# A change to a kernel

A Trainium2 kernel in Tile. Each change is traced through the code before it is run; then its result is given, and at the end why.

## The inputs

From the reference program:

~~~python
D_MODEL = 1024
BATCH = 1
SEQ = 512
DEPTH = 2
CHUNK = 64
N_A_LAYERS = DEPTH // 2
N_B_LAYERS = DEPTH - N_A_LAYERS
EPS = 1e-6
MA_HEADS = 8
MA_QK = 64
MA_V = D_MODEL // MA_HEADS
MA_CONV = 4
MA_QK_COLS = 2 * MA_HEADS * MA_QK
MA_PROJ = MA_QK_COLS + 2 * D_MODEL + 2 * MA_HEADS
SB_HEADS = 16
SB_DIM = D_MODEL // SB_HEADS
SB_BLOCK = 128
PEER_HEADS = 8
PEER_NKEYS = 128
PEER_EXPERTS = PEER_NKEYS * PEER_NKEYS
PEER_QDIM = 256
PEER_TOPK = 16
PEER_BLOCK = 128
kernel_name = 'hybrid_mlstm_stickbreaking_peer'
_drawn_inputs = setup_inputs
def setup_inputs(seed: int = 0) -> dict:
    key = jax.random.key(seed)
    ks = jax.random.split(key, 24)
    f32 = jnp.float32
    d = D_MODEL
    def nrm(k, shape, scale):
        return jax.random.normal(k, shape, f32) * scale
    def gain(k, shape):
        return 1.0 + 0.02 * jax.random.normal(k, shape, f32)
    if_base = jnp.concatenate([jnp.zeros((MA_HEADS,), f32), jnp.linspace(3.0, 6.0, MA_HEADS, dtype=f32)])
    return {
        'x': nrm(ks[0], (BATCH, SEQ, d), 1.0),
        'c': nrm(ks[1], (BATCH, d), 1.0),
        'ada_w': nrm(ks[2], (DEPTH, d, 6 * d), 0.5 * d ** -0.5),
        'ada_b': nrm(ks[3], (DEPTH, 6 * d), 0.01),
        'norm_mix_g': gain(ks[4], (DEPTH, d)),
        'norm_ffn_g': gain(ks[5], (DEPTH, d)),
        'ma_w_in': nrm(ks[6], (N_A_LAYERS, d, MA_PROJ), d ** -0.5),
        'ma_conv_w': nrm(ks[7], (N_A_LAYERS, MA_CONV, MA_QK_COLS), MA_CONV ** -0.5),
        'ma_b_if': if_base + nrm(ks[8], (N_A_LAYERS, 2 * MA_HEADS), 0.1),
        'ma_hnorm_g': gain(ks[9], (N_A_LAYERS, MA_HEADS, MA_V)),
        'ma_w_out': nrm(ks[10], (N_A_LAYERS, d, d), d ** -0.5),
        'kv_ada_w': nrm(ks[11], (d, 2 * d), 0.5 * d ** -0.5),
        'kv_ada_b': nrm(ks[12], (2 * d,), 0.01),
        'kv_norm_g': gain(ks[13], (d,)),
        'kv_w': nrm(ks[14], (d, 2 * d), d ** -0.5),
        'k_norm_g': gain(ks[15], (SB_DIM,)),
        'sb_w_q': nrm(ks[16], (N_B_LAYERS, d, d), d ** -0.5),
        'sb_q_norm_g': gain(ks[17], (N_B_LAYERS, SB_DIM)),
        'sb_w_out': nrm(ks[18], (N_B_LAYERS, d, d), d ** -0.5),
        'peer_w_q': nrm(ks[19], (DEPTH, d, PEER_HEADS * PEER_QDIM), d ** -0.5),
        'peer_sub_keys': nrm(ks[20], (DEPTH, 2, PEER_NKEYS, PEER_QDIM // 2), (PEER_QDIM // 2) ** -0.5),
        'peer_u': nrm(ks[21], (DEPTH, PEER_EXPERTS, d), d ** -0.5),
        'peer_v': nrm(ks[22], (DEPTH, PEER_EXPERTS, d), PEER_HEADS ** -0.5),
    }
def setup_inputs(seed=0):
    import zlib
    import numpy as np
    out = dict(_drawn_inputs(seed))
    spreads = {}
    factors = {'ada_b': 3.67,
     'norm_mix_g': 7.136,
     'norm_ffn_g': 4.581,
     'ma_hnorm_g': 8.0,
     'kv_ada_b': 8.0,
     'kv_norm_g': 8.0,
     'k_norm_g': 8.0,
     'sb_q_norm_g': 8.0}
    for name, (base, spread) in spreads.items():
        noise = np.random.default_rng([zlib.crc32(name.encode()), seed]).standard_normal(out[name].shape)
        drawn = base * np.exp(spread * noise) if base else spread * noise
        out[name] = __import__('jax').numpy.asarray(drawn.astype(out[name].dtype))
    for name, factor in factors.items():
        out[name] = (out[name] * factor).astype(out[name].dtype)
    return out
~~~

## The kernel

This version passes the check below. Parts that the changes do not touch are left out, as marked.

~~~python
from contextlib import ExitStack
import concourse.bass as bass
import concourse.tile as tile
from concourse import mybir
from concourse.masks import make_identity
F32 = mybir.dt.float32
F32R = mybir.dt.float32r
F16 = mybir.dt.float16
I32 = mybir.dt.int32
U32 = mybir.dt.uint32
AF = mybir.ActivationFunctionType
OP = mybir.AluOpType
AX = mybir.AxisListType
PSUM = bass.MemoryType.PSUM
DRAM = bass.MemoryType.DRAM
D = 1024
T = 512
KD = D // 128
EPS = 1e-6
NA = 128
LAYERS = 2
NGT = 1
ND = T - 128 * NGT
T0 = T - ND
NSUB = ND // 32
KPRE = 56
UROUTE = 230
UCHUNK = 22
RCHUNK = 2.2
KSB = 12
GSTEP = (6, 5, 4, 3, 2)
HLB = 4
CHUNK = 8
ROWS8 = ((0, 0), (0, 8), (1, 0), (2, 0))
NB4 = 13
NCAND = 8 * len(ROWS8) + 4 * NB4
GSCALE = 16384.0
MAGIC = 12582912.0
NEG = -3.0e38
TAP = None
def body(tc, nc, A, ctx):
    V, S, G, PE = nc.vector, nc.scalar, nc.gpsimd, nc.tensor
    const = ctx.enter_context(tc.tile_pool(name="const", bufs=1))
    xp = ctx.enter_context(tc.tile_pool(name="xp", bufs=1))
    wp = ctx.enter_context(tc.tile_pool(name="wp", bufs=3))
    dram = ctx.enter_context(tc.tile_pool(name="dram", bufs=1, space=DRAM))
    psA = ctx.enter_context(tc.tile_pool(name="psA", bufs=2, space=PSUM))
    def pp():
        return psA.tile([128, 512], F32, name="pp")
    cc = const.tile([128, KD], F32, name="cc")
    nc.sync.dma_start(cc, A["c"])
    csil = const.tile([128, KD], F32, name="csil")
    S.activation(csil, cc, AF.Silu)
    adab = const.tile([128, 14, KD], F32, name="adab")
    nc.sync.dma_start(adab[:, 0:12], A["ada_b"])
    nc.sync.dma_start(adab[:, 12:14], A["kv_ada_b"])
    mod = const.tile([128, 14, KD], F32, name="mod")
    gn = const.tile([128, 5, KD], F32, name="gn")
    nc.sync.dma_start(gn, A["gains"])
    geff = const.tile([128, 5, KD], F32, name="geff")
    ones = const.tile([128, 128], F32, name="ones")
    V.memset(ones, 1.0)
    eps = const.tile([128, 1], F32, name="eps")
    V.memset(eps, EPS)
    rt = const.tile([128, 4], F32, name="rt")
    scrap = const.tile([128, 1], F32, name="scrap")
    ident = const.tile([128, 128], F32, name="ident")
    make_identity(nc, ident)
    x = [xp.tile([128, T], F32, name=f"x{k}") for k in range(KD)]
    def hpair(pool):
        return [[pool.tile([128, T], F32R, name=f"h{a}{k}", bufs=1) for k in range(KD)] for a in "hl"]
    background = []
    def tick(n):
        for _ in range(min(n, len(background))):
            background.pop(0)()
    def split(hi, lo, src, eng):
        S.copy(hi, src)
        eng.tensor_tensor(lo, src, hi.bitcast(F32), op=OP.subtract)
    def wload(ap, eng):
        raw = wp.tile([128, 1024], F32, name="wraw")
        nc.sync.dma_start(raw, ap)
        hi = wp.tile([128, 1024], F32R, name="whi", bufs=HLB)
        lo = wp.tile([128, 1024], F32R, name="wlo", bufs=HLB)
        split(hi, lo, raw, eng)
        return hi, lo
    def proj(ps, w, h, t0=0):
        (hi, lo), (hh, hl) = w, h
        n = 0
        for k in range(KD):
            ws = slice(k * 128, (k + 1) * 128)
            for a, b in ((hi, hh), (hi, hl), (lo, hh)):
                PE.matmul(ps, a[:, ws], b[k][:, t0:T], start=n == 0, stop=n == 3 * KD - 1)
                n += 1
    def proj_v(ap, vt, pool, h, ticks=0):
        hh, hl = h
        for half in range(2):
            pv = [pool.tile([128, 512], F32, name=f"pv{t}", bufs=1) for t in range(4)]
            for kk in range(4):
                hi, lo = wload(ap[half, kk], G)
                tick(ticks)
                for k2 in range(2):
                    k = 2 * kk + k2
                    ws = slice(k2 * 512, (k2 + 1) * 512)
                    for t in range(4):
                        ts = slice(t * 128, (t + 1) * 128)
                        for i, (a, b) in enumerate(((hh, hi), (hh, lo), (hl, hi))):
                            PE.matmul(pv[t], a[k][:, ts], b[:, ws], start=k == 0 and i == 0, stop=k == KD - 1 and i == 2)
            for t in range(4):
                S.copy(vt[t][:, half * 512:(half + 1) * 512], pv[t])
    def ada(j, ap, pool, ring=None, flush=False):
        def start():
            acc[j] = pool.tile([128, 1024], F32, name="acc", bufs=2)
        def part(k):
            raw = ring[k % len(ring)] if ring else pool.tile([128, 1024], F32, name="araw", bufs=2)
            nc.sync.dma_start(raw, ap[k])
            if k == 0:
                V.tensor_scalar(acc[j], raw, csil[:, 0:1], None, op0=OP.mult)
            else:
                V.scalar_tensor_tensor(acc[j], raw, csil[:, k:k + 1], acc[j], op0=OP.mult, op1=OP.add)
        def end():
            ps = pp()
            for k in range(KD):
                PE.matmul(ps[:, k:k + 1], acc[j][:, k * 128:(k + 1) * 128], ones[:, 0:1], start=True, stop=True)
            V.tensor_tensor(mod[:, j], ps[:, 0:KD], adab[:, j], op=OP.add)
            if j in scale_of:
                gain(scale_of[j], j)
        def step(k):
            def run():
                if k == 0:
                    start()
                part(k)
                if k == KD - 1:
                    ends.append(end)
                if ends and (k == 3 or k == KD - 1 and flush):
                    ends.pop(0)()
            return run
        return [step(k) for k in range(KD)]
    acc, sums, ends = {}, {}, []
    scale_of = {1: 0, 4: 1, 7: 2, 10: 3, 13: 4}
    def gain(i, j):
        V.scalar_tensor_tensor(geff[:, i], mod[:, j], 1.0, gn[:, i], op0=OP.add, op1=OP.mult)
    def square(ss, k, pool, eng=None):
        if k == 0 and eng:
            sums[0] = pool.tile([128, T], F32, name="sqs", bufs=1)
            S.activation(sums[0], x[k], AF.Square)
            return
        sq = pool.tile([128, T], F32, name="sq", bufs=2)
        S.activation(sq, x[k], AF.Square)
        if eng and k < KD - 2:
            eng.tensor_tensor(sums[0], sums[0], sq, op=OP.add)
            return
        for a in ([sums[0]] if eng and k == KD - 2 else []) + [sq]:
            for t in range(4):
                PE.matmul(ss[:, t:t + 1], a[:, t * 128:(t + 1) * 128], ones[:, 0:1],
                          start=t == 0 and a is (sums[0] if eng else sq) and k == (KD - 2 if eng else 0),
                          stop=k == KD - 1 and t == 3)
    def sqrt_ahead():
        S.activation(scrap, eps, AF.Sqrt)
    def rstd(ss, pin=False):
        S.activation(rt, ss[:, 0:4], AF.Sqrt, bias=eps, scale=1.0 / D)
        r = V.reciprocal(rt, rt)
        if pin:
            tc.keep_in_program_order(r)
    def across(pool):
        pr = pp()
        for t in range(4):
            PE.matmul(pr[:, t * 128:(t + 1) * 128], rt[:, t:t + 1].to_broadcast([128, 128]), ident, start=True, stop=True)
        rr = pool.tile([128, T], F32, name="rr", bufs=1)
        V.tensor_copy(rr, pr)
        return rr
    def in_order():
        return tc.manual_schedule(engines={nc.vector.engine, nc.scalar.engine, nc.gpsimd.engine})
    def scaled(i, k, xa):
        S.activation(xa[k], x[k], AF.Copy, scale=geff[:, i, k:k + 1])
    def modulate(h, rr, i, xa, j, pool):
        for k in range(KD):
            u = pool.tile([128, T], F32, name="u", bufs=3)
            if k % 2:
                G.tensor_tensor(u, xa[k], rr, op=OP.mult)
            else:
                V.scalar_tensor_tensor(u, x[k], geff[:, i, k:k + 1], rr, op0=OP.mult, op1=OP.mult)
            sh = mod[:, j, k:k + 1]
            S.activation(h[0][k], u, AF.Identity, bias=sh)
            V.scalar_tensor_tensor(h[1][k], u, sh, h[0][k].bitcast(F32), op0=OP.add, op1=OP.subtract)
    def ada_of(l, j, pool, ring=None, flush=False):
        return ada(l * 6 + j, A["ada_w"][l, j], pool, ring, flush)
    def residual(e, ps, j):
        V.scalar_tensor_tensor(x[e], ps, mod[:, j, e:e + 1], x[e], op0=OP.mult, op1=OP.add)
    def out_proj(ap, j, h, pool, ticks=0):
        with tc.tile_pool(name="ss", bufs=1, space=PSUM) as sp:
            ss = sp.tile([128, 512], F32, name="ss")
# ... lines 192 to 201 left out
    def mlstm():
        with ExitStack() as st:
            keep = st.enter_context(tc.tile_pool(name="ml", bufs=1))
            s1 = st.enter_context(ExitStack())
            hin = s1.enter_context(tc.tile_pool(name="mlh", bufs=1))
            qk = [keep.tile([128, T], F32, name=f"qk{e}") for e in range(8)]
            vt = [keep.tile([128, D], F32, name=f"vt{t}") for t in range(4)]
            hx = hpair(hin)
            ahead = []
            with tc.tile_pool(name="nrm", bufs=1) as nrm:
                ss = pp()
                for k in range(KD):
                    square(ss, k, nrm)
                ms = ExitStack()
                ms.enter_context(tc.manual_schedule(engines={nc.tensor.engine, nc.vector.engine, nc.sync.engine}))
                for f in ada_of(0, 1, keep, vt):
                    f()
                rstd(ss)
                rr = across(nrm)
                for k in range(KD):
                    G.tensor_tensor(qk[k], x[k], rr, op=OP.mult)
                steps = ada_of(0, 0, keep, vt, True)
                for f in steps[:4]:
                    f()
                for k in range(KD):
                    S.activation(qk[k], qk[k], AF.Copy, scale=geff[:, 0, k:k + 1])
                for f in steps[4:]:
                    f()
                ahead += [wload(A["w_gate"], G), wload(A["w_qk"][0], G), wload(A["w_qk"][1], G)]
                for k in range(KD):
                    sh = mod[:, 0, k:k + 1]
                    S.activation(hx[0][k], qk[k], AF.Identity, bias=sh)
                    V.scalar_tensor_tensor(hx[1][k], qk[k], sh, hx[0][k].bitcast(F32), op0=OP.add, op1=OP.subtract)
                ms.close()
            for j in range(2, 6):
                background.extend(ada_of(0, j, keep))
            for j in range(2):
                background.extend(ada_of(1, j, keep))
            for j in range(2):
                background.extend(ada(12 + j, A["kv_ada_w"][j], keep, flush=j == 1))
            oc = keep.tile([128, 80], F32, name="oc")
            V.memset(oc, 0.0)
            V.memset(oc[:, 40:41], 1.0)
            cw = keep.tile([128, 8, 4], F32, name="cw")
            nc.sync.dma_start(cw, A["conv"])
            hg = keep.tile([128, 8], F32, name="hg")
            nc.sync.dma_start(hg, A["hnorm"])
            bif = keep.tile([8, 2], F32, name="bif")
            nc.sync.dma_start(bif, A["b_if"])
            sel = keep.tile([8, 8, 128], F32, name="sel")
            for h in range(8):
                V.tensor_copy(sel[:, h], ident[0:8, h:h + 1].to_broadcast([8, 128]))
            early = ExitStack()
            row = early.enter_context(tc.tile_pool(name="mlrow", bufs=1))
            wk = early.enter_context(tc.tile_pool(name="mlc", bufs=2))
            if True:
# ... lines 258 to 260 left out
                gi = row.tile([8, T], F32, name="gi")
                gf = row.tile([8, T], F32, name="gf")
# ... lines 263 to 266 left out
                lf = row.tile([8, T], F32, name="lf")
# ... lines 268 to 271 left out
                mt = row.tile([8, T], F32, name="mt")
                V.tensor_tensor_scan(mt, lf, gi, 0.0, OP.add, OP.max)
                bb = row.tile([8, T], F32, name="bb")
                for I in range(4):
                    s = slice(I * 128, (I + 1) * 128)
                    V.tensor_tensor_scan(bb[:, s], lf[:, s], lf[:, s], 0.0, OP.add, OP.bypass)
                em = lf
                S.activation(em, mt, AF.Exp, scale=-1.0)
                rw = keep.tile([8, T], F32, name="rw")
                V.tensor_tensor(rw, bb, mt, op=OP.subtract)
                pairs = [(I, J) for I in range(4) for J in range(I, 4)]
                cb = row.tile([8, 10, 128], F32, name="cb")
                for n, (I, J) in enumerate(pairs):
                    if I == J:
                        s = slice(I * 128, (I + 1) * 128)
                        V.tensor_tensor(cb[:, n], gi[:, s], bb[:, s], op=OP.subtract)
                    else:
                        V.tensor_scalar(cb[:, n], cb[:, n - 1], bb[:, J * 128 - 1:J * 128], None, op0=OP.add)
            for e in range(8):
                w = ahead.pop(0) if ahead else wload(A["w_qk"][e], G)
                tick(2 if e > 1 else 0)
                ps = pp()
                proj(ps, w, hx)
                buf = wk.tile([128, T + 3], F32, name="cbuf")
                V.memset(buf[:, 0:3], 0.0)
                S.copy(buf[:, 3:T + 3], ps)
                cv = wk.tile([128, T], F32, name="cv")
# ... lines 299 to 303 left out
            for n in range(10):
                PE.transpose(pc[:, n * 8:(n + 1) * 8], cb[:, n], ident[0:8, 0:8])
            for J in range(4):
                PE.transpose(pc[:, 80 + J * 8:88 + J * 8], em[:, J * 128:(J + 1) * 128], ident[0:8, 0:8])
            cols = keep.tile([128, 14, 8], F32, name="cols")
            V.tensor_copy(cols.rearrange("p a b -> p (a b)"), pc[:, 0:112])
            early.close()
            wk = s1.enter_context(tc.tile_pool(name="mlw", bufs=2))
            with tc.tile_pool(name="mlpv", bufs=1, space=PSUM) as pvp:
                proj_v(A["w_v"], vt, pvp, hx, 3)
            og = [wk.tile([128, T], F32, name=f"og{e}", bufs=1) for e in range(8)]
            num = [keep.tile([128, T], F32, name=f"num{e}") for e in range(8)]
            def gate_steps():
                for e in range(8):
                    hi, lo = wload(A["w_o"][e], G)
                    ps = pp()
                    n = 0
                    for k in range(KD):
                        ws = slice(k * 128, (k + 1) * 128)
                        for a, b in ((hi, hx[0]), (hi, hx[1]), (lo, hx[0])):
                            PE.matmul(ps, a[:, ws], b[k], start=n == 0, stop=n == 3 * KD - 1)
                            n += 1
                            if n == 3 * KD:
                                S.copy(og[e], ps)
                            yield
            gates = gate_steps()
            def gate(n):
                for _ in range(n):
                    next(gates, None)
            with tc.tile_pool(name="mlps", bufs=1, space=PSUM) as pq:
                dn = pq.tile([40, T], F32, name="dn")
                def total(c, src):
                    PE.matmul(dn, oc[:, 40 - c:80 - c], src, start=c == 0, stop=c == 39)
                def rows_of(h):
                    rb = pq.tile([128, T], F32, name="rb", bufs=2)
                    PE.matmul(rb, sel[:, h], rw, start=True, stop=True)
                    return rb
                def scores_of(h, I):
                    e, r0 = h // 2, 64 * (h % 2)
                    rows = slice(r0, r0 + 64)
                    sp = pq.tile([128, T], F32, name="sp", bufs=2)
                    PE.matmul(sp[:, I * 128:T], qk[4 + e][rows, I * 128:I * 128 + 128], qk[e][rows, I * 128:T],
                              start=True, stop=True)
                    return sp
                def weights_of(h, I, rb, sp):
                    lo, s = I * 128, slice(I * 128, T)
                    Dm = wk.tile([128, T], F32, name="Dm")
                    for J in range(I, 4):
                        js = slice(J * 128, (J + 1) * 128)
                        n = pairs.index((I, J))
                        if I == J:
                            V.tensor_scalar(Dm[:, js], rb[:, js], cols[:, n, h:h + 1], 0.0, op0=OP.add, op1=OP.min)
                            S.activation(Dm[:, js], Dm[:, js], AF.Exp)
                        else:
                            S.activation(Dm[:, js], rb[:, js], AF.Exp, bias=cols[:, n, h:h + 1])
                    G.affine_select(Dm[:, lo:lo + 128], Dm[:, lo:lo + 128], pattern=[[1, 128]], compare_op=OP.is_ge,
                                    fill=0.0, base=0, channel_multiplier=-1)
                    Pm = wk.tile([128, T], F32, name=f"P{min(I, 1)}")
                    V.scalar_tensor_tensor(Pm[:, s], sp[:, s], 0.125, Dm[:, s], op0=OP.mult, op1=OP.mult)
                    return Pm
                ms = ExitStack()
                ms.enter_context(tc.manual_schedule(engines={nc.tensor.engine}))
                rb = rows_of(0)
                late = None
                for h in range(8):
                    tick(4)
                    pn = pq.tile([128, T], F32, name="pn")
                    sps = [scores_of(h, 0), scores_of(h, 1)]
                    P0 = None
                    for I in range(4):
                        Pm = weights_of(h, I, rb, sps[I])
                        gate(GSTEP[I])
                        if I == 0 and late:
                            total(32 + h - 1, late)
                        s = slice(I * 128, T)
                        PE.matmul(pn[:, s], vt[I][:, h * 128:(h + 1) * 128], Pm[:, s], start=I == 0, stop=I == 3)
                        if I < 2:
                            sps.append(scores_of(h, I + 2))
                        if I == 0:
                            P0 = Pm
                        else:
                            G.tensor_tensor(P0[:, s], P0[:, s], Pm[:, s], op=OP.add)
                    if h < 7:
# ... lines 387 to 390 left out
                    late = wk.tile([128, T], F32, name="cv")
# ... lines 392 to 396 left out
                rows2 = keep.tile([8, 2, T], F32, name="rows2")
# ... lines 398 to 403 left out
                dm = keep.tile([128, 4, 8], F32, name="dm")
# ... lines 405 to 415 left out
            keep2 = st.enter_context(tc.tile_pool(name="ml2", bufs=1))
            wk = st.enter_context(tc.tile_pool(name="mlw2", bufs=2))
            hout = hpair(keep2)
            with tc.tile_pool(name="mlps2", bufs=2, space=PSUM) as pq:
                for h in range(8):
                    rb = pq.tile([128, T], F32, name="rb")
# ... lines 422 to 424 left out
                    y = wk.tile([128, T], F32, name="cv")
# ... lines 426 to 429 left out
    def stick():
        with ExitStack() as st:
            keep = st.enter_context(tc.tile_pool(name="sb", bufs=1))
            s1 = st.enter_context(ExitStack())
            hin = s1.enter_context(tc.tile_pool(name="sbh", bufs=1))
            wk = s1.enter_context(tc.tile_pool(name="sbw", bufs=2))
            hx = hpair(hin)
            hq = hpair(s1.enter_context(tc.tile_pool(name="sbq", bufs=1)))
            nrm = s1.enter_context(tc.tile_pool(name="sbn", bufs=1))
            kT = [keep.tile([128, T], F32, name=f"kT{e}") for e in range(8)]
            qT = [keep.tile([128, T], F32, name=f"qT{e}") for e in range(8)]
# ... lines 441 to 447 left out
            g2 = keep.tile([128, 2], F32, name="g2")
            nc.sync.dma_start(g2, A["qk_gain"])
            V.tensor_scalar(g2[:, 1:2], g2[:, 1:2], 0.125, None, op0=OP.mult)
            oc = keep.tile([128, 2], F32, name="oc2")
# ... lines 452 to 454 left out
            vt = [keep.tile([128, D], F32, name=f"sv{t}") for t in range(4)]
            nq = keep.tile([128, 4, 16], F32, name="nq")
            rq = keep.tile([128, 4, 16], F32, name="rq")
            with tc.tile_pool(name="sbps", bufs=1, space=PSUM) as pq:
                ssk = pq.tile([128, 4, 16], F32, name="ssk")
                for e in range(8):
# ... lines 461 to 465 left out
                    sq = wk.tile([128, T], F32, name="sq2")
# ... lines 467 to 473 left out
                rk = keep.tile([128, 4, 16], F32, name="rk")
                S.activation(rk, ssk, AF.Sqrt, bias=eps, scale=1.0 / 64.0)
                V.reciprocal(rk, rk)
                for e in range(8):
                    ps = pp()
                    rx = wk.tile([128, 4, 2, 64], F32, name="rx")
# ... lines 480 to 484 left out
                ssq = pq.tile([128, 4, 16], F32, name="ssq")
                for e in range(8):
# ... lines 487 to 491 left out
                    sq = wk.tile([128, T], F32, name="sq2")
# ... lines 493 to 501 left out
            wk = st.enter_context(tc.tile_pool(name="sbw2", bufs=2))
            oh, ol = hpair(wk)
            with tc.tile_pool(name="sbps2", bufs=1, space=PSUM) as pq:
                def scores(h):
# ... lines 506 to 508 left out
                    for J in range(4):
                        n = (J + 1) * 128
                        js = slice(J * 128, n)
                        z = pq.tile([128, T], F32, name="z", bufs=3)
                        PE.matmul(z[:, :n], qT[e][rows, js], kT[e][rows, :n], start=True, stop=True)
                        p = wk.tile([128, T], F32, name=f"p{J}")
                        m = wk.tile([128, T], F32, name="m", bufs=3)
# ... lines 516 to 521 left out
                        ex = wk.tile([128, T + 1], F32, name="ex", bufs=3)
# ... lines 523 to 528 left out
                def mix(h, ps):
                    e, r0 = h // 2, 64 * (h % 2)
                    rows = slice(r0, r0 + 64)
                    aT = wk.tile([128, 4, T], F32, name="aT")
                    for J in range(4):
                        tp = pq.tile([128, 4, 128], F32, name="tp", bufs=2)
# ... lines 535 to 537 left out
                    po = pq.tile([128, T], F32, name="po")
# ... lines 539 to 549 left out
    iota = const.tile([128, 128], F16, name="iota")
    G.iota(iota, pattern=[[1, 128]], base=0, channel_multiplier=0, allow_small_or_imprecise_dtypes=True)
    def bc(a, *dims):
        return a.to_broadcast([128, *dims])
    def top16(m, ix, s):
        V.max(m[:, 0:8], s)
        V.max_index(ix[:, 0:8], m[:, 0:8], s)
        V.match_replace(s, m[:, 0:8], s, NEG)
        V.max(m[:, 8:16], s)
        V.max_index(ix[:, 8:16], m[:, 8:16], s)
    def route(t, tv, ti, sc, gdst, out):
        cd = sc.tile([128, 8, NCAND], F32, name="cd")
        s1, s2 = tv[:, 0::2], tv[:, 1::2]
# ... lines 563 to 568 left out
        gt = sc.tile([128, 8, 16], F32, name="gt")
        px = sc.tile([128, 8, 16], U32, name="px")
# ... lines 571 to 573 left out
        eg = sc.tile([128, 8, 16], F32, name="eg")
# ... lines 575 to 578 left out
        def small(name, dt=F32):
            return sc.tile([128, 128], dt, name=name)
        def floor(dst, src, step):
            V.tensor_scalar(dst, src, 1.0 / step, -0.5 + 0.5 / step, op0=OP.mult, op1=OP.add)
            V.tensor_scalar(dst, dst, MAGIC, None, op0=OP.add)
            V.tensor_scalar(dst, dst, MAGIC, None, op0=OP.subtract)
# ... lines 585 to 593 left out
        V.tensor_scalar(up, pf, 32.0, None, op0=OP.is_ge)
        yield 0.2
        V.tensor_scalar(d, f8, 1.0, 0.0, op0=OP.subtract, op1=OP.max)
# ... lines 597 to 599 left out
        V.tensor_tensor(e, e, up, op=OP.mult)
        yield 0.2
        V.tensor_tensor(ii, d, e, op=OP.add)
        yield 0.2
        V.tensor_scalar(e, f8, 1.0, 8.0, op0=OP.is_equal, op1=OP.mult)
# ... lines 605 to 607 left out
        V.tensor_tensor(d, d, e, op=OP.add)
# ... lines 609 to 611 left out
        V.tensor_tensor(e, e, d, op=OP.subtract)
        yield 0.2
        V.tensor_tensor(e, e, up, op=OP.mult)
        yield 0.2
        V.tensor_tensor(jj, d, e, op=OP.add)
        yield 0.2
        t16 = sc.tile([128, 16, 16], F16, name="t16")
# ... lines 619 to 621 left out
        for n, src in enumerate((ii, jj)):
            pd = sc.tile([128, 128, 2], F16, name="pd")
            V.tensor_copy(pd, bc(src[:, :, None], 128, 2))
            yield 0.2
            eq = sc.tile([128, 128, 16], F16, name="eq", bufs=1)
# ... lines 627 to 641 left out
        sm = sc.tile([128, 8], F32, name="sm")
        V.tensor_reduce(sm, eg, axis=AX.X, op=OP.add)
# ... lines 644 to 647 left out
        yield 0.2
        out.extend(res)
    def peer(l):
        U, Vw, Ur, Vr = A["u"][l], A["v"][l], A["u_rows"][l], A["v"][l].rearrange("a p d -> (a p) d")
        Gd = dram.tile([NSUB, 128, 128 * 32], F32, name=f"g{l}")
        with ExitStack() as st:
            kp = st.enter_context(tc.tile_pool(name="pk", bufs=1))
            ap = st.enter_context(tc.tile_pool(name="pact", bufs=2))
            htok = [kp.tile([128, D], F32, name=f"htok{i}") for i in range(NGT)]
            pidx = [kp.tile([128, 128], I32, name=f"pidx{i}") for i in range(NGT)]
            pg = [kp.tile([128, 128], F32, name=f"pg{i}") for i in range(NGT)]
            spill = [kp.tile([128, ND], F32, name=f"sp{a}") for a in range(KSB)]
            spd = [dram.tile([128, ND], F32, name=f"spd{l}_{a}") for a in range(KSB, KPRE)]
            h = hpair(kp)
            with tc.tile_pool(name="pnrm", bufs=1) as nrm:
                xa = [nrm.tile([128, T], F32, name=f"xa{k}") for k in range(KD)]
                with in_order():
                    for k in range(1, KD, 2):
                        scaled(l * 2 + 1, k, xa)
                    rr = across(nrm)
                    modulate(h, rr, l * 2 + 1, xa, l * 6 + 3, nrm)
            h0 = [kp.tile([128, KD, 128], F32, name=f"h0{i}") for i in range(NGT)]
            for i in range(NGT):
                for k in range(KD):
                    c = slice(i * 128, (i + 1) * 128)
                    G.tensor_tensor(h0[i][:, k], h[0][k][:, c].bitcast(F32), h[1][k][:, c].bitcast(F32), op=OP.add)
            def act_steps(a, ga):
                hi, lo = wload(U[a], G)
                ps = pp()
                n = 0
                for k in range(KD):
                    ws = slice(k * 128, (k + 1) * 128)
                    for p, q in ((hi, h[0]), (hi, h[1]), (lo, h[0])):
                        PE.matmul(ps[:, :ND], p[:, ws], q[k][:, T0:T], start=n == 0, stop=n == 3 * KD - 1)
                        n += 1
                        if n == 3 * KD:
                            S.activation(ga, ps[:, :ND], AF.Gelu)
                        yield
            def act(a, ga):
                for _ in act_steps(a, ga):
                    pass
            def early_acts():
                for a in range(KPRE):
                    if a < KSB:
                        yield from act_steps(a, spill[a])
                    else:
                        ga = ap.tile([128, ND], F32, name="ga")
                        yield from act_steps(a, ga)
                        nc.scalar.dma_start(spd[a - KSB], ga)
            with ExitStack() as s1:
                pq = s1.enter_context(tc.tile_pool(name="pps", bufs=1, space=PSUM))
                lst = s1.enter_context(tc.tile_pool(name="plst", bufs=1))
                tv = [lst.tile([128, 16, 16], F32, name=f"tv{t}") for t in range(4)]
                ti = [lst.tile([128, 16, 16], U32, name=f"ti{t}") for t in range(4)]
                with tc.tile_pool(name="pq", bufs=2) as sc:
                    keys = sc.tile([128, 2, 128], F32, name="keys", bufs=1)
                    nc.sync.dma_start(keys, A["keys"][l])
                    for e in range(16):
                        w = wload(A["peer_q"][l, e], G)
                        ps = pp()
                        proj(ps, w, h)
                        qf = sc.tile([128, T], F32, name="qf")
                        S.copy(qf, ps)
                        sp = pq.tile([128, 4, 128], F32, name="sp", bufs=2)
                        for t in range(4):
                            PE.matmul(sp[:, t], qf[:, t * 128:(t + 1) * 128], keys[:, e % 2], start=True, stop=True)
                        sf = sc.tile([128, 4, 128], F32, name="sf", bufs=4)
                        S.copy(sf, sp)
                        for t in range(4):
                            top16(tv[t][:, e], ti[t][:, e], sf[:, t])
                sc = s1.enter_context(tc.tile_pool(name="psc", bufs=1))
                gp = s1.enter_context(tc.tile_pool(name="pg", bufs=2))
                i4 = bc(iota.rearrange("p (a b) -> p a b", b=2)[:, None], CHUNK, 64, 2)
                def pairs(o):
                    return o.rearrange("p t (a b) -> p t a b", b=2)
                acts = early_acts()
                def run(n):
                    for _ in range(n):
                        next(acts, None)
                s1.enter_context(tc.manual_schedule(engines={nc.tensor.engine, nc.vector.engine}))
                def routed(t):
                    gg = sc.tile([128, 128], F32, name="gg")
                    keys = []
                    yield from route(t, tv[t], ti[t], sc, gg, keys)
                    tp = pq.tile([128, 3, 128], F32, name="tp")
                    for i, s in enumerate((*keys, gg)):
                        PE.transpose(tp[:, i], s, ident)
                    aT, bT, gh, gl = (lst.tile([128, 128, 2], F16, name=n, bufs=2) for n in ("aT", "bT", "gh", "gl"))
                    gs = sc.tile([128, 128], F32, name="gs")
                    yield 0.5
                    V.tensor_copy(aT, bc(tp[:, 0][:, :, None], 128, 2))
                    V.tensor_copy(bT, bc(tp[:, 1][:, :, None], 128, 2))
                    yield 0.7
                    V.tensor_scalar(gs, tp[:, 2], GSCALE, None, op0=OP.mult)
                    V.tensor_copy(gh, bc(gs[:, :, None], 128, 2))
                    V.tensor_tensor(gl, bc(gs[:, :, None], 128, 2), gh, op=OP.subtract)
                    heads[t] = aT, bT, gh, gl
                    yield 0.7
                def gathered(t):
                    keys = []
                    yield from route(t, tv[t], ti[t], sc, pg[t], keys)
                    V.scalar_tensor_tensor(pidx[t], keys[0], 128.0, keys[1], op0=OP.mult, op1=OP.add)
                    yield 0.2
                def advance(gen, us):
                    while us > 0:
                        d = next(gen, None)
                        if d is None:
                            return
                        us -= d
                heads = {}
                gen = routed(NGT)
                advance(gen, 24)
                run(UROUTE)
                advance(gen, 1e9)
                for i in range(NGT):
                    for q in range(2):
                        ps = pp()
                        for k in range(4):
                            PE.transpose(ps[:, k * 128:(k + 1) * 128], h0[i][:, 4 * q + k], ident)
                        S.copy(htok[i][:, q * 512:(q + 1) * 512], ps)
                for t in range(NGT, 4):
                    gen = routed(t + 1) if t < 3 else gathered(0)
                    aT, bT, gh, gl = heads[t]
                    for sub in range(4):
                        stg = gp.tile([128, 128, 32], F32, name="stg")
                        for c in range(32 // CHUNK):
                            o = sub * 32 + c * CHUNK
                            def dup(s):
                                return bc(s[:, o:o + CHUNK][:, :, None, :], CHUNK, 64, 2)
                            oB = gp.tile([128, CHUNK, 128], F16, name="oB", bufs=3)
                            oA = gp.tile([128, CHUNK, 128], F16, name="oA", bufs=1)
                            oH = gp.tile([128, CHUNK, 128], F16, name="oH", bufs=3)
                            oL = gp.tile([128, CHUNK, 128], F16, name="oL", bufs=3)
                            V.tensor_tensor(pairs(oB), i4, dup(bT), op=OP.is_equal)
                            V.tensor_tensor(pairs(oA), i4, dup(aT), op=OP.is_equal)
                            V.tensor_tensor(pairs(oH), pairs(oA), dup(gh), op=OP.mult)
                            V.tensor_tensor(pairs(oL), pairs(oA), dup(gl), op=OP.mult)
                            advance(gen, RCHUNK)
                            run(UCHUNK)
                            for j in range(CHUNK // 4):
                                gps = pq.tile([128, 4, 128], F32, name="gps", bufs=2)
                                for i in range(4):
                                    n = 4 * j + i
                                    PE.matmul(gps[:, i], oB[:, n], oH[:, n], start=True, stop=False)
                                    PE.matmul(gps[:, i], oB[:, n], oL[:, n], start=False, stop=True)
                                k = c * CHUNK + 4 * j
                                S.activation(stg[:, :, k:k + 4].rearrange("p a t -> p t a"), gps, AF.Copy,
                                             scale=1.0 / GSCALE)
                        nc.scalar.dma_start(Gd[(t - NGT) * 4 + sub], stg.rearrange("p a t -> p (a t)"))
                    advance(gen, 1e9)
                run(24 * KPRE)
            with ExitStack() as s1:
                yq = s1.enter_context(tc.tile_pool(name="py", bufs=1, space=PSUM))
                vp = s1.enter_context(tc.tile_pool(name="pv", bufs=2))
                nt = ND // 128
                y = [[yq.tile([128, 512], F32, name=f"y{t}_{d}") for d in range(2)] for t in range(nt)]
                pre, post = list(range(KPRE // 4)), list(range(KPRE // 4, NA // 4))
                order = []
                for n, g in enumerate(post):
                    order.append(g)
                    while pre and len(pre) > (KPRE // 4) * (1 - (n + 1) / len(post)):
                        order.append(pre.pop(0))
                order += pre
                uw = [vp.tile([128, 128], F32, name=f"uw{i}", bufs=1) for i in range(NGT)]
                yt = [vp.tile([128, D], F32, name=f"yt{i}", bufs=1) for i in range(NGT)]
                def gather(rows, i, n):
                    r = vp.tile([128, D], F32, name="rows", bufs=4)
                    tc.keep_in_program_order(G.indirect_dma_start(
                        out=r, out_offset=None, in_=rows,
                        in_offset=bass.IndirectOffsetOnAxis(ap=pidx[i][:, n:n + 1], axis=0)))
                    return r
                def gather_u(i, n):
                    r = gather(Ur, i, n)
                    V.scalar_tensor_tensor(r, r, 1.0, htok[i], op0=OP.mult, op1=OP.mult, accum_out=uw[i][:, n:n + 1])
                def gather_w(i):
                    S.activation(uw[i], uw[i], AF.Gelu)
                    V.tensor_tensor(uw[i], uw[i], pg[i], op=OP.mult)
                def gather_v(i, n):
                    r = gather(Vr, i, n)
                    if n == 0:
                        V.tensor_scalar(yt[i], r, uw[i][:, 0:1], None, op0=OP.mult)
                    else:
                        V.scalar_tensor_tensor(yt[i], r, uw[i][:, n:n + 1], yt[i], op0=OP.mult, op1=OP.add)
# ... lines 831 to 836 left out
                def gload(g):
                    gbs[g] = vp.tile([128, NSUB, 128], F32, name="gb")
                    nc.sync.dma_start(gbs[g], Gd[:, :, g * 128:(g + 1) * 128].rearrange("s p c -> p s c"))
                def weights(a):
# ... lines 841 to 844 left out
                    else:
                        ga = ap.tile([128, ND], F32, name="ga")
# ... lines 847 to 850 left out
                    W = vp.tile([128, ND], F32, name="W")
                    V.tensor_tensor(W.rearrange("p (s t) -> p s t", t=32), ga.rearrange("p (s t) -> p s t", t=32),
                                    gbs[a // 4][:, :, (a % 4) * 32:(a % 4) * 32 + 32], op=OP.mult)
                    Wh = vp.tile([128, ND], F32R, name="Wh")
                    Wl = vp.tile([128, ND], F32R, name="Wl")
# ... lines 856 to 873 left out
                for f, *args in todo:
                    f(*args)
                s1.enter_context(in_order())
                ys = [yt[i] for i in range(NGT)]
                if l + 1 < LAYERS:
                    sqrt_ahead()
                for t in range(nt):
                    o = vp.tile([128, D], F32, name="rows", bufs=4)
# ... lines 882 to 884 left out
                for k in range(KD):
                    ps = pp()
                    for t in range(4):
                        PE.transpose(ps[:, t * 128:(t + 1) * 128], ys[t][:, k * 128:(k + 1) * 128], ident)
                    residual(k, ps, l * 6 + 5)
                    if l + 1 < LAYERS:
                        square(y[0][0], k, vp, (V, G)[k % 2])
                if l + 1 < LAYERS:
                    rstd(y[0][0])
    for k in range(KD):
        nc.sync.dma_start(x[k], A["x"][:, k])
    mlstm()
    if TAP: TAP("mix0", nc, x)
# ... lines 898 to 902 left out
    for k in range(KD):
        nc.sync.dma_start(A["out"][:, k], x[k])
def layout(inputs):
    import numpy as np
    I = {k: np.asarray(v) for k, v in inputs.items()}
    def cc(a):
        return np.ascontiguousarray(a)
    def wt(w):
        return cc(w.reshape(8, 128, w.shape[1] // 128, 128).transpose(2, 1, 0, 3).reshape(-1, 128, 1024))
    def wv(w):
        return cc(w.reshape(4, 2, 128, 2, 512).transpose(3, 0, 2, 1, 4).reshape(2, 4, 128, 1024))
    def col(g):
        return cc(g.reshape(-1, 8, 128).transpose(2, 0, 1))
# ... lines 916 to 950 left out
def build(nc, arrays):
    A = {n: nc.dram_tensor("in_" + n, a.shape, mybir.dt.from_np(a.dtype), kind="ExternalInput").ap()
         for n, a in arrays.items()}
    A["out"] = nc.dram_tensor("out_x", (128, 8, 512), F32, kind="ExternalOutput").ap()
    for n in ("u", "u_rows", "v"):
        A[n] = [A[f"{n}{l}"] for l in range(LAYERS)]
    with tile.TileContext(nc, schedule_with_timeline_sim=True) as tc:
        with ExitStack() as ctx:
            body(tc, nc, A, ctx)
def kernel(**inputs):
    import numpy as np
    import concourse.bacc as bacc
    from concourse.bass_utils import run_bass_kernel_spmd as run
    arrays = layout(inputs)
    nc = bacc.Bacc("TRN2", target_bir_lowering=False, num_devices=1)
    build(nc, arrays)
    r = run(nc, [{"in_" + n: a for n, a in arrays.items()}], core_ids=[0])
    o = r.results[0]["out_x"]
    return np.ascontiguousarray(o.transpose(1, 0, 2).reshape(1024, 512).T)[None]
~~~

## The check

Each version is built for the chip and then run in the instruction-level simulator with its race detector on. The run must end, and the outputs must be finite and agree with the reference within bounds. A version can fail by a data race, a semaphore race, a deadlock, NaN or inf, wrong values, a read of memory that it has not written, or a refusal by the build. The simulator fills memory that was never written with NaN and refuses most reads of bytes that still belong to an earlier tile. Tile gives a tile its slot at its first write; tiles of one tag take their slots in the order in which the code first writes them, while other ready work may be reordered; a deadlock over slots is found when the kernel is built.

## Change 1, to the kernel above

~~~diff
--- before.py
+++ after.py
@@ -27,7 +27,7 @@
 UROUTE = 230
 UCHUNK = 22
 RCHUNK = 2.2
-KSB = 12
+KSB = 4
 GSTEP = (6, 5, 4, 3, 2)
 HLB = 4
 CHUNK = 8
@@ -109,12 +109,15 @@
                 S.copy(vt[t][:, half * 512:(half + 1) * 512], pv[t])
     def ada(j, ap, pool, ring=None, flush=False):
         def start():
-            acc[j] = pool.tile([128, 1024], F32, name="acc", bufs=2)
+            acc[j] = (apool[0] if pool is wp else pool).tile([128, 1024], F32, name="acc", bufs=1 if pool is wp else 2)
         def part(k):
-            raw = ring[k % len(ring)] if ring else pool.tile([128, 1024], F32, name="araw", bufs=2)
+            raw = ring[k % len(ring)] if ring else (apool[0] if pool is wp else pool).tile([128, 1024], F32, name="araw",
+                                                             bufs=2)
             nc.sync.dma_start(raw, ap[k])
             if k == 0:
-                V.tensor_scalar(acc[j], raw, csil[:, 0:1], None, op0=OP.mult)
+                first = V.tensor_scalar(acc[j], raw, csil[:, 0:1], None, op0=OP.mult)
+                if j in (2, 8):
+                    tc.keep_in_program_order(first)
             else:
                 V.scalar_tensor_tensor(acc[j], raw, csil[:, k:k + 1], acc[j], op0=OP.mult, op1=OP.add)
         def end():
@@ -135,7 +138,7 @@
                     ends.pop(0)()
             return run
         return [step(k) for k in range(KD)]
-    acc, sums, ends = {}, {}, []
+    acc, sums, ends, apool = {}, {}, [], [None]
     scale_of = {1: 0, 4: 1, 7: 2, 10: 3, 13: 4}
     def gain(i, j):
         V.scalar_tensor_tensor(geff[:, i], mod[:, j], 1.0, gn[:, i], op0=OP.add, op1=OP.mult)
@@ -171,7 +174,7 @@
     def in_order():
         return tc.manual_schedule(engines={nc.vector.engine, nc.scalar.engine, nc.gpsimd.engine})
     def scaled(i, k, xa):
-        S.activation(xa[k], x[k], AF.Copy, scale=geff[:, i, k:k + 1])
+        tc.keep_in_program_order(S.activation(xa[k], x[k], AF.Copy, scale=geff[:, i, k:k + 1]))
     def modulate(h, rr, i, xa, j, pool):
         for k in range(KD):
             u = pool.tile([128, T], F32, name="u", bufs=3)
@@ -234,11 +237,7 @@
                     V.scalar_tensor_tensor(hx[1][k], qk[k], sh, hx[0][k].bitcast(F32), op0=OP.add, op1=OP.subtract)
                 ms.close()
             for j in range(2, 6):
-                background.extend(ada_of(0, j, keep))
-            for j in range(2):
-                background.extend(ada_of(1, j, keep))
-            for j in range(2):
-                background.extend(ada(12 + j, A["kv_ada_w"][j], keep, flush=j == 1))
+                background.extend(ada_of(0, j, keep, flush=j == 5))
             oc = keep.tile([128, 80], F32, name="oc")
             V.memset(oc, 0.0)
             V.memset(oc[:, 40:41], 1.0)
@@ -289,7 +288,7 @@
                         V.tensor_scalar(cb[:, n], cb[:, n - 1], bb[:, J * 128 - 1:J * 128], None, op0=OP.add)
             for e in range(8):
                 w = ahead.pop(0) if ahead else wload(A["w_qk"][e], G)
-                tick(2 if e > 1 else 0)
+                tick(2 if e else 0)
                 ps = pp()
                 proj(ps, w, hx)
                 buf = wk.tile([128, T + 3], F32, name="cbuf")
@@ -310,7 +309,7 @@
             early.close()
             wk = s1.enter_context(tc.tile_pool(name="mlw", bufs=2))
             with tc.tile_pool(name="mlpv", bufs=1, space=PSUM) as pvp:
-                proj_v(A["w_v"], vt, pvp, hx, 3)
+                proj_v(A["w_v"], vt, pvp, hx, 1)
             og = [wk.tile([128, T], F32, name=f"og{e}", bufs=1) for e in range(8)]
             num = [keep.tile([128, T], F32, name=f"num{e}") for e in range(8)]
             def gate_steps():
@@ -366,7 +365,7 @@
                 rb = rows_of(0)
                 late = None
                 for h in range(8):
-                    tick(4)
+                    tick(1)
                     pn = pq.tile([128, T], F32, name="pn")
                     sps = [scores_of(h, 0), scores_of(h, 1)]
                     P0 = None
@@ -755,6 +754,12 @@
                             return
                         us -= d
                 heads = {}
+                if l == 0:
+                    apool[0] = sc
+                    for j in range(2):
+                        background.extend(ada_of(1, j, wp))
+                    for j in range(2):
+                        background.extend(ada(12 + j, A["kv_ada_w"][j], wp, flush=j == 1))
                 gen = routed(NGT)
                 advance(gen, 24)
                 run(UROUTE)
@@ -783,6 +788,7 @@
                             V.tensor_tensor(pairs(oH), pairs(oA), dup(gh), op=OP.mult)
                             V.tensor_tensor(pairs(oL), pairs(oA), dup(gl), op=OP.mult)
                             advance(gen, RCHUNK)
+                            tick(1 if c != 1 else 0)
                             run(UCHUNK)
                             for j in range(CHUNK // 4):
                                 gps = pq.tile([128, 4, 128], F32, name="gps", bufs=2)
@@ -795,6 +801,7 @@
                                              scale=1.0 / GSCALE)
                         nc.scalar.dma_start(Gd[(t - NGT) * 4 + sub], stg.rearrange("p a t -> p (a t)"))
                     advance(gen, 1e9)
+                tick(len(background))
                 run(24 * KPRE)
             with ExitStack() as s1:
                 yq = s1.enter_context(tc.tile_pool(name="py", bufs=1, space=PSUM))
@@ -888,7 +895,7 @@
                         PE.transpose(ps[:, t * 128:(t + 1) * 128], ys[t][:, k * 128:(k + 1) * 128], ident)
                     residual(k, ps, l * 6 + 5)
                     if l + 1 < LAYERS:
-                        square(y[0][0], k, vp, (V, G)[k % 2])
+                        square(y[0][0], k, vp, G)
                 if l + 1 < LAYERS:
                     rstd(y[0][0])
     for k in range(KD):
~~~

### Trace

1. The diff, hunk by hunk.
- `KSB = 12` becomes 4: eight fewer `sp{a}` SBUF tiles, and the DRAM `spd` list runs over 4..55.
- `ada`: if `pool is wp`, `acc` comes from `apool[0]` with `bufs=1` instead of 2, and `araw` comes from the same pool with `bufs=2`. The k=0 product is kept in program order for j in (2, 8).
- `apool = [None]` is created.
- `scaled` is kept in program order.
- `mlstm` background: four vectors remain (j=2..5, with a flush at 5). The two of layer 1 and the two of kv leave.
- Ticks in `mlstm` change: `2 if e else 0`, 1 in `proj_v`, 1 per head.
- `peer`, l == 0: `apool[0] = sc`, and 32 steps are queued for `mod` indices 6, 7, 12, 13.
- `peer` chunk loop: `tick(1 if c != 1 else 0)` before `run(UCHUNK)`, then `tick(len(background))` after the t loop.
- Final `square` uses G for every k.

2. Does the smaller `KSB` leave a buffer unwritten? `early_acts` sends a < 4 to `spill[a]` and the rest to `spd[a - KSB]`. The list has 56 - 4 = 52 tiles and the indices run 0..51. The reader `weights` is partly left out, so its branch cannot be read. The writes cover every entry.

3. Is there space for the new tags in `sc`? Added per partition: `acc` 1 x 4096 plus `araw` 2 x 4096 = 12288 bytes. Removed: 8 tiles x 384 x 4 = 12288 bytes. The net change in peer is zero.

4. Is the pool chosen the intended one? `ada_of(1, j, wp)` passes `wp`, so `pool is wp` holds, and `apool[0]` is set before the first `tick` in peer. `sc` there is the `psc` pool, entered on `s1` and open through the chunk loop. The name `sc` was rebound after the `pq` pool closed, so the right one is stored.

5. Does the mlstm background drain? 4 x 8 = 32 steps are queued. The visible ticks are 7 x 2 = 14, then 8 in `proj_v`, then 8 heads: 30. Two steps (k=6 and k=7 of j=5) would be left for lines that are left out, such as `out_proj` with its `ticks` argument. Those lines are not printed, so whether the two run there stays open. The next steps hold for a leftover of 0.

6. Now `acc` with one slot. When does each `acc[j]` get its last read? `step(KD - 1)` only does `ends.append(end)`. The call is made under `if ends and (k == 3 or k == KD - 1 and flush)`. So, without flush, `end` of vector j runs at k == 3 of the vector after it. Its matmuls `PE.matmul(ps[:, k:k + 1], acc[j][:, ...], ones...)` are the last readers of `acc[j]`.

The first write of the next `acc` is at k == 0: `V.tensor_scalar(acc[j], raw, csil[:, 0:1], ...)`. In program order, the next tile's first write comes three steps before the old tile's last read. With two buffers that overlap was covered; with one it is not.

7. Run by hand, leftover 0. Ticks come at c = 0, 2, 3 of each `sub`, three per sub.
- Sub 0: index 6, k=0,1,2. `acc[6]` takes the single slot.
- Sub 1: k=3,4,5. `ends` is empty, so nothing is popped at k=3.
- Sub 2: c=0 gives k=6; c=2 gives k=7 and appends `end` of 6; c=3 gives index 7, k=0. `start` makes a second `acc` tile, and its first write needs the slot of `acc[6]`.
- Sub 3: c=0, 2, 3 give k=1, 2, 3 of index 7. Only the last of these emits `end` of 6.

So the V write of `acc[7]` waits for PE matmuls emitted about one whole sub later.

8. Can those PE matmuls be moved ahead of the wait? The scope is `s1.enter_context(tc.manual_schedule(engines={nc.tensor.engine, nc.vector.engine}))`, entered before the loop and open until `s1` closes. Both engines therefore keep code order.

On PE, before `end` of 6, stand the `gps` matmuls of sub 3, c=0: `PE.matmul(gps[:, i], oB[:, n], oH[:, n], ...)`. Their operands are written by `V.tensor_tensor(pairs(oB), ...)` and `V.tensor_tensor(pairs(oH), ...)` of that same chunk. On V these stand behind the `tensor_scalar` that opens `acc[7]`.

The Trainium skill's PSUM page states that the VectorE queue is strict FIFO and that MATMULs start and complete in program order, so the hardware would not pass the blocked instruction either.

The cycle is: V write of `acc[7]` -> release of `acc[6]` -> PE `end` of 6 -> PE `gps` of sub 3 c=0 -> V `oB` of sub 3 c=0 -> V write of `acc[7]`.

9. Could anything break the cycle? The flush applies only to the second kv vector (index 13), at k=7, so it does not help index 6. `keep_in_program_order` touches only j in (2, 8), and only adds order. `tick(len(background))` comes after the loop. No other line calls `end` early.

10. The remaining places. `araw` with two slots is read by the V product right after each load, so it drains in order. The G-only `square`: `sums[0]` is written by S at k=0, G adds for k=1..5, and the sums reach PE at k=6; operands are SBUF only and legal for GpSimd. The readers of `mod[:, 6]` and `mod[:, 12]` come after peer(0), which would have been in time. The pin in `scaled` keeps S code order and adds no new operand.

11. Weighing. The slot cycle in steps 6 to 8 does not depend on timing: it follows from one `acc` slot, the delayed `end`, and the fixed order on both engines. The two possibly undrained steps of step 5 are uncertain and would come on top. The forecast is that the scheduler finds no way to place the first write of `acc[7]`, and the build reports a deadlock over slots.

Verdict before the run: it deadlocks (chance of passing: 5 in 100).

### Result

The version deadlocked.

~~~text
DeadlockException: Deadlock detected!
Tile araw_4844 (needed by I-4845, InstDMACopy from kernel.py::116) is waiting for a slot of tag 'araw' (without tag= or offset=, a tile's tag is its name) of pool 'psc' (bufs=2); all of that tag's slots are held by araw_4656, araw_4721.
Tile acc_4655 (needed by I-4658, InstTensorScalarPtr from kernel.py::118) is waiting for a slot of tag 'acc' (without tag= or offset=, a tile's tag is its name) of pool 'psc' (bufs=1); all of that tag's slots are held by acc_3873.
Tile whi_5022 (needed by I-5024, InstTensorCopy from kernel.py::77) is waiting for a slot of tag 'whi' (without tag= or offset=, a tile's tag is its name) of pool 'wp' (bufs=4); all of that tag's slots are held by whi_4739, whi_4801, whi_4866, whi_4941.
Tile wraw_5293 (needed by I-5294, InstDMACopy from kernel.py::81) is waiting for a slot of tag 'wraw' (without tag= or offset=, a tile's tag is its name) of pool 'wp' (bufs=3); all of that tag's slots are held by wraw_5020, wraw_5092, wraw_5208.
If the tiles on a line above must be live at the same time, raise bufs= for their tag or give some of them another tag.
  line 973, in kernel: build(nc, arrays)
  line 964, in build: with tile.TileContext(nc, schedule_with_timeline_sim=True) as tc:
~~~

## Trying a fix

Steps 6 to 8 found it: `acc_4655`, needed by I-4658 at line 118, is `acc[7]`; `acc_3873`, the only slot of 'psc', is `acc[6]`. The `araw` line is the queue behind it. A repair must emit `end` before the next `start`; a second slot costs 4096 bytes.

~~~diff
--- before.py
+++ after.py
@@ -135,5 +135,5 @@
                 if k == KD - 1:
                     ends.append(end)
-                if ends and (k == 3 or k == KD - 1 and flush):
+                if ends and (k == 3 or k == KD - 1 and (flush or pool is wp)):
                     ends.pop(0)()
             return run
~~~

Each vector queued with `wp` now runs `end` at its own k=7, so the readers of `acc[6]` precede the first write of `acc[7]` on PE and V, and code order is a valid schedule. The `pp()` tile of `end` may meet one half-finished act tile: two tiles, two slots. Space is unchanged, and 36 ticks cover 32 steps. Left-out readers of `KSB` remain the main doubt. Chance of passing: 86 in 100.

The patched version passed the check.

The run confirms that emitting `end` at its own k=7 removes the deadlock; the patched version was not run on a chip. It cures the fault and keeps one `acc` slot. It gives up the delay of `end` to k=3 of the next vector. In the try, "the only slot of 'psc'" is too wide: `acc` has one slot there, `araw` two. "A repair must" is too strict: a second `acc` slot would break this cycle too, but whether it fits was not tried. The other hunks ran together, none tested alone. No other printed place needs mending.

## Why change 1 failed

Tile's rule decides: a tile gets its slot at its first write, and with one slot that write waits for the last use of the tile before it. The section on the check states the first half; the message shows the wait. Before the change `bufs=2` protected the delayed `end`: the next vector wrote to the second slot while the old `acc` was still to be read.

On a chip. The build stops while the instructions are being ordered, so no program exists and nothing reaches a chip.

The trace in hindsight. Steps 6 to 8 decided it. The message's `acc` line shows the slot wait in their cycle; the rest of the cycle is read from the code.

Step 9's "only j in (2, 8)" is right for `ada` alone: the change pins `scaled` as well, which has no part in the cycle.

Step 10 is false for the failing version in "so it drains in order": both `araw` slots stay held, because their products are stuck on V. In the patched version nothing blocks those products.

Step 5 left the leftover open. The id gaps, 4656 to 4721 to 4844, likely fit none left, since chunk c=1 has no tick. Step 10's claim about readers of `mod` rests on left-out lines.

To carry over. When a tag's `bufs` is cut in code that defers a tile's last read into a later tile's steps, compare the code position of that read with the first write that needs its slot, and check whether data dependences and engines held in program order close a cycle between them.
